# A change to a kernel

A Trainium2 kernel in Tile. Each change is traced through the code before it is run; then its result is given, and at the end why.

## The inputs

From the reference program:

~~~python
D_MODEL = 1024
BATCH = 1
SEQ = 1024
DEPTH = 2
N_MIXERS = 2
N_HEADS = 16
HEAD_DIM = D_MODEL // N_HEADS
CONV_WIDTH = 3
BRANCHES = ((128, 1), (512, 4), (2048, 16))
NUM_BUCKETS = 32
MAX_DISTANCE = 2048
D_FF = ((8 * D_MODEL // 3 + 255) // 256) * 256
EPS = 1e-6
NEG_INF = -1e30
kernel_name = "hybrid_shortconv_dilated_attn_swiglu"
_drawn_inputs = setup_inputs
def setup_inputs(seed: int = 0) -> dict:
    key = jax.random.key(seed)
    ks = jax.random.split(key, 14)
    n_conv = (DEPTH + 1) // 2
    n_attn = DEPTH // 2
    f32 = jnp.float32
    nrm = lambda k, shape, scale: jax.random.normal(k, shape, f32) * scale
    return {
        "x": nrm(ks[0], (BATCH, SEQ, D_MODEL), 1.0),
        "mix_norm": 1.0 + nrm(ks[1], (DEPTH, D_MODEL), 0.05),
        "ffn_norm": 1.0 + nrm(ks[2], (DEPTH, D_MODEL), 0.05),
        "final_norm": 1.0 + nrm(ks[3], (D_MODEL,), 0.05),
        "conv_w_in": nrm(ks[4], (n_conv, D_MODEL, 3 * D_MODEL), D_MODEL ** -0.5),
        "conv_kernel": nrm(ks[5], (n_conv, CONV_WIDTH, D_MODEL), CONV_WIDTH ** -0.5),
        "conv_w_out": nrm(ks[6], (n_conv, D_MODEL, D_MODEL), D_MODEL ** -0.5),
        "attn_w_qkv": nrm(ks[7], (n_attn, D_MODEL, 3 * D_MODEL), D_MODEL ** -0.5),
        "attn_w_out": nrm(ks[8], (n_attn, D_MODEL, D_MODEL), D_MODEL ** -0.5),
        "rel_bias": nrm(ks[9], (NUM_BUCKETS, N_HEADS), 0.2),
        "ffn_w_gate": nrm(ks[10], (DEPTH, D_MODEL, D_FF), D_MODEL ** -0.5),
        "ffn_w_up": nrm(ks[11], (DEPTH, D_MODEL, D_FF), D_MODEL ** -0.5),
        "ffn_w_down": nrm(ks[12], (DEPTH, D_FF, D_MODEL), D_FF ** -0.5),
    }
def setup_inputs(seed=0):
    import zlib
    import numpy as np
    out = dict(_drawn_inputs(seed))
    spreads = {}
    factors = {'rel_bias': 3.245}
    for name, (base, spread) in spreads.items():
        noise = np.random.default_rng([zlib.crc32(name.encode()), seed]).standard_normal(out[name].shape)
        drawn = base * np.exp(spread * noise) if base else spread * noise
        out[name] = __import__('jax').numpy.asarray(drawn.astype(out[name].dtype))
    for name, factor in factors.items():
        out[name] = (out[name] * factor).astype(out[name].dtype)
    return out
~~~

## The kernel

This version passes the check below. Parts that the changes do not touch are left out, as marked.

~~~python
import math
from itertools import chain
from contextlib import ExitStack
import numpy as np
import concourse.bass as bass
import concourse.tile as tile
from concourse import bass_isa, mybir
from concourse._compat import with_exitstack
F32 = mybir.dt.float32
F32R = mybir.dt.float32r
AF = mybir.ActivationFunctionType
ALU = mybir.AluOpType
PSUM = bass.MemoryType.PSUM
DRAM = bass.MemoryType.DRAM
S = 1024
# ... lines 16 to 18 left out
KT = D // 128
FT = DF // 128
HALF = 512
NPAIR = H // 2
EPS = 1e-6
NEG = -1e30
NBUCKET = 32
MAXDIST = 2048
WINOGRAD = (1, 2, 6, 5, 7, 3, 4)
DEEP, DEEPER = (2, 4), 10
def paired(pairs, chunk, tiles):
    order = [f for c in range(0, pairs, chunk) for a in range(2) for f in range(2 * c + a, 2 * (c + chunk), 2)]
    return order + list(range(2 * pairs, tiles))
# ... lines 32 to 38 stand in the diff
AO = 5
DEEP_ORDER = (1, 2, 5, 6, 7, 3, 4)
A1, E1 = 23, 31
A2, E2 = 95, 7
N1, N2 = A1 * E1, A2 * E2
L1 = 15 * A1 + 16
L2 = 3 * A2 + 64
G0 = N1
G3 = G0 + N2
NG = G3 + 64
def t5_bucket(dist):
    exact = NBUCKET // 2
    df = np.maximum(dist, 1).astype(np.float32)
# ... lines 52 to 72 left out
def trunk(ctx: ExitStack, tc: tile.TileContext, x, gains_in, cwi, ck, cwo, wqkv, wo, relb,
          wg, wu, wd, oneh, ident, out):
    nc = tc.nc
    consts = ctx.enter_context(tc.tile_pool(name="consts", bufs=1))
    pages = ctx.enter_context(tc.tile_pool(name="pages", bufs=1))
# ... lines 78 to 80 left out
    def page(name, dt=F32):
        return pages.tile([128, 1024], dt, name=name, tag="page", bufs=PAGES)
    scope = {}
    def half_page(name, dt=F32):
        return scope["pool"].tile([128, 512], dt, name=name, tag="half", bufs=scope["halves"])
    def bank():
        return psum.tile([128, 512], F32, name="bank", tag="bank")
    def half(h):
        return slice(h * HALF, (h + 1) * HALF)
# ... lines 90 to 92 left out
    ones = consts.tile([128, 128], F32)
# ... lines 94 to 97 left out
    def split(src, dst=None, eng=nc.vector):
        w = src.shape[1]
        if dst is None:
            if w <= HALF:
                t = page("w", F32R)
                dst = t[:, :w], t[:, HALF:HALF + w]
            else:
                dst = page("w_hi", F32R)[:, :w], page("w_lo", F32R)[:, :w]
        hi, lo = dst
        nc.scalar.activation(hi, src, AF.Copy)
        eng.tensor_tensor(out=lo, in0=src, in1=hi, op=ALU.subtract)
        return hi, lo
    raw_src, raw_tile, raw_state = [], {}, [0]
    ops, made, op_state = [], {}, [0, 0]
    combos, raw_base, sums_of = {}, {}, {}
    def load_raw(upto):
        while raw_state[0] < min(upto + 1, len(raw_src)):
            i = raw_state[0]
            raw_tile[i] = page("raw")
            nc.sync.dma_start(raw_tile[i][:, :raw_src[i].shape[1]], raw_src[i])
            raw_state[0] += 1
    def get_raw(i, ahead=2):
        load_raw(i + ahead)
        return raw_tile[i]
    def ensure(upto):
        while op_state[0] < min(upto + 1, len(ops)):
            key = ops[op_state[0] + 1][0] if op_state[0] + 1 < len(ops) else None
            if key in sums_of:
                sums_of.pop(key)()
            made[op_state[0]] = ops[op_state[0]][1]()
            op_state[0] += 1
    def take(key, ahead=1):
        i = op_state[1]
        assert ops[i][0] == key, (ops[i][0], key)
        ensure(i + ahead)
        op_state[1] += 1
        return made.pop(i)
    def add_slab(key, src):
        i = len(raw_src)
        raw_src.append(src)
        ops.append((key, lambda: split(get_raw(i)[:, :src.shape[1]])))
    def add_pair(u, rows, w, eng, upto, low=()):
        t = {}
        def combo(a, b, op):
            c = half_page("combo")[:, :w]
            eng.tensor_tensor(out=c, in0=a, in1=b, op=op)
            return c
        def raw(m, n, h):
            load_raw(upto(m))
            return raw_tile[rows[n]][:, h * w:h * w + w]
        def summed(m):
            if m not in t:
                if m == 7:
                    t[7] = combo(raw(7, 0, 0), raw(7, 1, 0), ALU.subtract)
                elif m == 3:
                    t[3] = combo(raw(3, 0, 1), t[6], ALU.subtract)
                else:
                    t[5] = combo(raw(6, 1, 0), raw(6, 1, 1), ALU.add)
                    t[6] = combo(t[5], raw(6, 0, 0), ALU.subtract)
            return t[m]
        def part(m):
            if m in (1, 2, 4):
                src = raw(m, *{1: (0, 0), 2: (0, 1), 4: (1, 1)}[m])
            else:
                src = summed(m) if m == 6 else (summed(m), t.pop(m))[0]
            return split(src, None, nc.vector)
        combos[u] = summed
        sums_of.update({("m", u, m): lambda m=m: summed(m) for m in (6, 7, 3)})
        return {m: (("m", u, m), lambda m=m: part(m)) for m in WINOGRAD}
    def add_deep(unit, key, u, rows, upto):
        sums, shared = {m: {} for m in DEEP}, {}
        def block(m, v, h):
            return raw_tile[rows[v][m // 4]][:, HALF + h * 256:HALF + h * 256 + 256]
        def sums_of(j, m):
            t, x = sums[m], lambda v, h: block(m, v, h)
            for i, a, b, op in ((5, (1, 0), (1, 1), ALU.add), (6, 5, (0, 0), ALU.subtract),
# ... lines 174 to 182 left out
        def part(i):
            load_raw(upto(i))
            w = page("w", F32R)
            return [split(source(m, i), (w[:, j * HALF:j * HALF + 256], w[:, j * HALF + 256:j * HALF + HALF]),
                          nc.vector)
                    for j, m in enumerate(DEEP)]
        def early(op):
            w = op()
            run(*[sums_of(j, m) for j, m in enumerate(DEEP)])
            return w
        name, op = unit[5]
        unit[5] = name, lambda: early(op)
        unit.update({DEEPER + i: (("deep", (key, u), i), lambda i=i: part(i)) for i in WINOGRAD})
# ... lines 196 to 206 stand in the diff
                deep = [(u + 1, DEEPER + i) for i in DEEP_ORDER]
                order += deep[:4] + [(u + 1, 3), deep[4]] + [(u + 2, 1)] * (u + 2 < nu) + deep[5:]
            return order
        for u in range(4, nu - 1):
            order += [(u, 6), (u, 5), (u, 7), (u + 1, 1), (u + 1, 2), (u, 4), (u, 3)]
        u = nu - 1
        return order + [(u, m) for m in (6, 5, 7, 4, 3)]
    def add_units(key, nu, column):
        units, slabs, base = [], {}, len(raw_src)
# ... lines 216 to 226 stand in the diff
                ahead = {m: 2 * u + 1 for m in WINOGRAD}
            else:
                ahead = {m: 2 * u + a for m, a in {1: 0 if u > 4 else 3, 6: 1, 5: 2, 7: 3, 3: 3}.items()}
            units.append(add_pair((key, u), [base + r for r in rows], HALF,
                                  nc.vector,
                                  lambda m, a=ahead: base + a[m],
                                  {0: (5, 4), 1: (2, 5, 4), 2: (1, 2)}.get(u, ()) if key == CONV else ()))
            if key != CONV and u > 4 and u % 2:
                add_deep(units[u], key, u, [[base + r - 2 * (1 - v) for r in rows] for v in range(2)],
                         lambda i, u=u: base + 2 * u + {1: 1, 2: 1, 3: 3, 4: 3}.get(i, 2))
        raw_src.extend(slabs[r] for r in range(2 * nu))
        ops.extend(units[u][m] for u, m in unit_order(nu, key == CONV))
    def add_down(key, w, pairs, chunk, last):
        for c in range(0, pairs, chunk):
            cols = slice(c * 256, (c + chunk) * 256)
            for n in range(0, KT, 4):
                r = len(raw_src)
                raw_src.extend(w[n + b][:, cols] for b in range(4))
                two = [add_pair((key, c, n + b), (r + b, r + b + 1), chunk * 128,
                                nc.vector,
                                lambda m, r=r: r + (3, 3, 6, 6, 4, 4, 5)[m - 1],
                                (1, 2, 6) if key == CONV and n == 0 else ()) for b in (0, 2)]
                ops.extend(t[m] for m in WINOGRAD for t in two)
        if key == CONV:
            for n in range(KT):
                add_slab(("co", 0, n), w[n][:, :CO * 128])
        for n in range(KT):
            add_slab(last + (n,), w[n][:, CO * 128 if key == CONV else pairs * 256:])
# ... lines 255 to 257 left out
    add_units(CONV, 3 * KT // 2, lambda u, n: cwi[(1, 2, 0)[u % 3] * KT + u // 3 * 2 + n])
    add_down(CONV, cwo, CONV_PAIRS, CONV_CHUNK, ("co", 1))
# ... lines 260 to 270 left out
    def product(w, ks, acts, banks):
        whi, wlo = w
        n = len(ks)
        for i, k in enumerate(ks):
            ahi, alo = acts[k]
            a = slice(i * 128, (i + 1) * 128)
            first, last = i == 0, i == n - 1
            for (c0, c1), b in banks.items():
                s = slice(c0, c1)
                b = b[:, :c1 - c0]
                nc.tensor.matmul(b, whi[:, a], ahi[:, s], start=first, stop=False)
# ... lines 282 to 284 left out
    def run(*gens):
        for _ in zip(*gens):
            pass
        for g in gens:
            for _ in g:
                pass
    HALVES = ((0, HALF), (HALF, S))
    def two_banks():
        return {c: bank() for c in HALVES}
# ... lines 294 to 297 left out
    X = [None] * KT
    class Norm:
        def __init__(self, gi):
            self.g = gi
            self.h = {}
            self.acc = self.rstd = None
# ... lines 304 to 310 left out
        def square(self, k, c0=0, c1=S, eng=nc.vector):
            s = slice(c0, c1)
            if self.acc is None:
                self.acc = page("acc")
                self.rstd = page("rstd")
            acc = self.acc
            if k == 0:
                nc.scalar.activation(acc[:, s], X[k][:, s], AF.Square)
                self.flush()
                return
            sq = page("sq")
            nc.scalar.activation(sq[:, s], X[k][:, s], AF.Square)
            self.flush()
            self.put_off = lambda: eng.tensor_tensor(out=acc[:, s], in0=acc[:, s], in1=sq[:, s], op=ALU.add)
        def add(self, k):
            hi, lo = page("h_hi", F32R), page("h_lo", F32R)
            nc.scalar.activation(hi, X[k], AF.Identity, scale=self.gain(k))
# ... lines 328 to 333 stand in the diff
                self.acc, self.rstd = page("acc"), page("rstd")
            acc = self.acc[:, s]
            if k == 1:
                self.odd = half_page("acc2")
            to = half_page("sq") if k > 1 else self.odd if k else acc
            nc.scalar.activation(to, X[k][:, s], AF.Square)
            if 1 < k < 6:
                nc.gpsimd.dma_start(out=(acc, self.odd)[k % 2], in_=to, accum_op=ALU.add)
            add = lambda t: nc.vector.tensor_tensor(out=acc, in0=acc, in1=t, op=ALU.add)
            if k == KT - 1:
                self.flush()
                add(self.odd)
                self.odd = None
            if k > 5:
                self.put_off = lambda: add(to)
        def stats(self, c0, c1):
# ... lines 350 to 352 left out
            b = bank()
            for t in range(nt):
                nc.tensor.matmul(b[:, t:t + 1], self.acc[:, c0 + 128 * t:c0 + 128 * t + 128], ones[:, 0:1],
# ... lines 356 to 368 left out
            for p0, n, diag in diags:
                b = bank()
                nc.tensor.matmul(b[:, :n], ones, diag[:, :n], start=True, stop=True)
                nc.scalar.activation(self.rstd[:, p0:p0 + n], b[:, :n], AF.Copy)
    def add_to_x(n, banks):
        for (c0, c1), b in banks.items():
            nc.vector.tensor_tensor(out=X[n][:, c0:c1], in0=X[n][:, c0:c1], in1=b[:, :c1 - c0], op=ALU.add)
    tables = dram.tile([H, G3], F32, name="tables")
    def bias_tables():
# ... lines 378 to 385 left out
        t = [page("t0"), page("t1")]
        for oh, (c0, c1) in zip(ohs, cols):
            w, g = c1 - c0, int(c0 >= G0)
            b = bank()
# ... lines 390 to 400 left out
        nc.vector.tensor_tensor(out=b2, in0=m, in1=d, op=ALU.add)
        nc.gpsimd.dma_start(tables[:, 0:G0], t[0][:H, :G0])
        nc.gpsimd.dma_start(tables[:, G0:G3], t[1][:H, :N2])
    class Strassen:
        def __init__(self, key, norm, nu, pairs, chunk, tiles, source):
            self.key, self.norm, self.nu, self.order = key, norm, nu, unit_order(nu, key == CONV)
            self.pairs, self.chunk, self.tiles, self.source = pairs, chunk, tiles, source
            self.b = {m: [None] * 4 for m in range(1, 8)}
            self.parts = {(q, m): dram.tile([128, HALF], F32, name=f"part_{key}_{q}_{m}")
                          for q in range(pairs) for m in range(1, 8)}
            self.plain = {f: dram.tile([128, S], F32, name=f"plain_{key}_{f}") for f in range(2 * pairs, tiles)}
            self.st, self.quads, self.hid, self.deep = {}, {}, {}, {}
            self.banks = set()
            self.ahead = 2
            self.slow = ((0, chunk - 1),)
        def page(self, m, k):
            p = page("b", F32R)
            self.b[m][k] = p[:, :HALF], p[:, HALF:]
            return self.b[m][k]
        def hi(self, m, k, t, eng=nc.vector):
            hi, lo = self.page(m, k)
            nc.scalar.activation(hi, t, AF.Copy)
            return lambda: eng.tensor_tensor(out=lo, in0=t, in1=hi, op=ALU.subtract)
        def mm(self, u, m, b, start=False, ahead=None):
            hi, lo = take(("m", (self.key,) + u, m), ahead or self.ahead)
# ... lines 426 to 435 left out
        def add(self, t, b):
            nc.vector.tensor_tensor(out=t, in0=t, in1=b, op=ALU.add)
            return t
        def bank(self):
            b = bank()
            self.banks.add(b.tensor.name)
            return b
        def fresh(self, v, name):
            return half_page(name) if v.tensor.name in self.banks else v
        def first(self, u):
            d = self.st[u]
            if "q" in d:
                self.add(d["u1"], d.pop("q"))
            return d["u1"]
        def products(self, filled, hooks={}):
            for n, (u, m) in enumerate(self.order):
                d = self.st.setdefault(u, {})
                if m > DEEPER:
                    self.deeper(u, m - DEEPER)
                elif self.key != CONV and u > 3:
# ... lines 456 to 461 left out
        def whole(self, u, m, d):
            if m == 1:
                d["p"] = self.bank()
            elif m in (2, 5):
                d["q" if m == 2 else "r"] = self.bank()
            self.mm((u,), m, d["q" if m == 2 else "r" if m in (5, 3) else "p"], m in (1, 2, 5))
            if m in (1, 6, 7):
                d[{1: "u1", 6: "u2", 7: "u3"}[m]] = self.save(d["p"])
            if (u, m) == (0, 6):
                self.first(0)
            if m == 4:
                self.out(u, (1, 0), d.pop("p"))
            elif m == 3:
# ... lines 475 to 482 stand in the diff
            if m == 1:
                d["p"] = self.bank()
            elif m == 5:
                d["r"] = self.bank()
            b = d["r" if m in (5, 3) else "p"]
            self.mm((u,), m, b, m in (1, 5), 3 if u % 2 and m == 7 else None)
            if m in (1, 6, 7):
                d[{1: "u1", 6: "u2", 7: "u3"}[m]] = self.save(b)
            elif m == 3:
                self.out(u, (0, 1), self.add(d.pop("u2"), d.pop("r")))
            if m in (5, 7) and "u3" in d and "r" in d:
                t = half_page("c22")
                nc.vector.tensor_tensor(out=t, in0=d["u3"], in1=d["r"], op=ALU.add)
                self.out(u, (1, 1), t)
        def deeper(self, u, i):
            ws = take(("deep", (self.key, u), i), 3)
            n = len(self.deep[DEEP[0]][i])
            for m, (hi, lo), to in zip(DEEP, ws, ("u1", "u3")):
                d = self.st[u].setdefault(m, {})
                if i in (1, 2, 5):
                    d[{1: "p", 2: "q", 5: "r"}[i]] = bank()[:, :256]
# ... lines 504 to 510 left out
                t = self.st[u - 1 + (i in (5, 7, 4))][to]
                self.add(t[:, 256:] if i in (6, 5, 7, 3) else t[:, :256], b)
            if i == WINOGRAD[-1]:
                for c, to in (((0, 0), "u1"), ((1, 0), "u3")):
                    for v in (u - 1, u):
                        self.out(v, c, self.st[v][to])
                del self.st[u - 1], self.st[u]
        def deepen(self, m):
# ... lines 519 to 521 left out
            def whole(h, c):
                t = half_page("deep")
                for k in range(2):
                    pool(t[:, k * 256:k * 256 + 256], *quarter(2 * h + k, c), ALU.add)
                return t
            def parts(t, place):
                if place == "b":
                    to = [quarter(k, 1) for k in range(2)]
                else:
                    if place == "page":
                        w = page("t", F32R)
                        hi, lo = w[:, :HALF], w[:, HALF:]
                    else:
                        hi, lo = half_page("t", F32R), half_page("t", F32R)
                    to = [[x[:, k * 256:k * 256 + 256] for x in (hi, lo)] for k in range(2)]
                    split(t, (hi, lo))
                    return to
                for k in range(2):
                    split(t[:, k * 256:k * 256 + 256], to[k])
                return to
# ... lines 542 to 555 left out
            d[6] = parts(t2, "half" if m == 2 else "page")
            yield
            d[7] = parts(t3, "page")
            yield
            d[4] = parts(t4, "half" if m == 2 else "page")
            while self.now <= self.order.index((3, m)):
                yield
            d[5] = parts(t1, "b")
        def store(self, q, c, g):
            if q >= self.pairs:
                nc.gpsimd.dma_start(self.plain[2 * q + c[0]][:, half(c[1])], g)
# ... lines 567 to 581 left out
            make(6, t[7], b11, ALU.add)
# ... lines 583 to 587 left out
        def load_x(self, *ns):
            for n in ns:
                X[n] = page("x")
                nc.sync.dma_start(X[n], self.source[n])
        def feed(self, c):
            tiles = None
            for m in WINOGRAD + (None,):
# ... lines 595 to 608 left out
        def feed_last(self, fs=None):
            for f in fs or self.plain:
                t = page("hin")
# ... lines 612 to 614 left out
        def down(self, c, n, feed):
            p, r = {}, {}
            later = {2: (1,), 6: (3,), 5: (4,), 7: (6,), 3: (5,), 4: (7,)}
            def add(n, h, b):
                nc.vector.tensor_tensor(out=X[n][:, half(h)], in0=X[n][:, half(h)], in1=b, op=ALU.add)
            for m in WINOGRAD:
                for k in (n, n + 2):
                    if m == 1:
                        p[k] = bank()
                    if m == 5:
                        r[k] = bank()
                    b = bank() if m == 2 else r[k] if m in (3, 5) else p[k]
                    self.mm((c, k), m, b, m in (1, 2, 5), 4)
                    add(k + (m in (5, 7, 4)), int(m in (6, 5, 7, 3)), b)
                next(feed, None)
                if c == n == 0:
                    self.load_x(*later.get(m, ()))
# ... lines 632 to 636 left out
        def at(self, u, m):
            return self.base + self.order.index((u, m))
        def run(self, start, hooks={}):
            self.base = op_state[1]
            last = self.nu - 1
            def filled(n):
                start(n)
                if self.key != CONV:
                    self.now = n + 1
                    i = self.order.index((3, 4))
                    if n == i - 10:
                        prep.append(self.deepen(2))
                    if n == i - 1:
                        prep.append(self.deepen(4))
                    for p in prep:
                        next(p, None)
                if self.key == CONV:
                    self.below(n, last)
                else:
                    if self.order[n][0] == last and n >= self.at(last, DEEPER + 6) - self.base:
                        next(feed, None)
                    if self.order[n] == (last, DEEPER + 7):
                        self.load_x(0, 2)
                        ensure(self.at(last, DEEPER + 4) + 4)
                self.idle(n)
            prep = []
            if self.key == CONV:
# ... lines 664 to 670 left out
                feed = self.feed(c + self.chunk) if c + self.chunk < self.pairs else self.feed_last()
                self.down(c, 4, feed)
            run(feed)
    class Conv(Strassen):
        def __init__(self, norm):
            super().__init__(CONV, norm, 3 * KT // 2, CONV_PAIRS, CONV_CHUNK, KT, x)
            self.c, self.g, self.y, self.waiting = {}, {}, {}, []
            self.ready = False
            self.low = self.halved(range(CO))
        def operand(self, m, k, n, t):
            hi, lo = self.page(m, k)
            nc.scalar.activation(hi, t, AF.Identity, scale=self.norm.gain(n))
# ... lines 683 to 689 stand in the diff
            for k in range(4):
                self.operand(1, k, k, X[k][:, a])
            yield
            for k in range(4):
                self.operand(2, k, 4 + k, X[4 + k][:, a])
            yield
# ... lines 696 to 703 stand in the diff
                stt(t2[k], X[k][:, a], gain(k), t3[k], op0=ALU.mult, op1=ALU.add)
                nxt = self.hi(6, k, t2[k])
                if lo:
                    lo()
                lo = nxt
                if k == 1:
                    yield
            lo()
            yield
            los = [self.hi(7, k, t3[k]) for k in range(4)]
            for lo in los:
                lo()
            yield
            for k in range(4):
                eng = nc.vector
                eng.tensor_tensor(out=X[k][:, b], in0=X[k][:, b], in1=X[k][:, a], op=ALU.subtract)
# ... lines 720 to 732 left out
        def pad(self, t, h):
            p = scope["pool"].tile([128, 64], F32, name="pad", tag="pad", bufs=4)
# ... lines 735 to 738 left out
        def conv(self, t, j, h):
# ... lines 740 to 745 left out
            for i, w in ((1, 32), (0, 64)):
                for o, a in ((y[:, w:], g[:, :HALF - w]), (y[:, :w], p[:, 64 - w:])):
                    nc.vector.scalar_tensor_tensor(o, a, tap(i), o, op0=ALU.mult, op1=ALU.add)
            eng = nc.vector
            eng.tensor_tensor(out=y, in0=y, in1=self.norm.rstd[:, half(h)], op=ALU.mult)
            self.y[t, h] = y
            yield 4
        def work(self, u, c, v):
            q, part = divmod(u, 3)
            t, h = c
            if part == 0:
                self.c[c] = self.fresh(v, "c")
                nc.vector.tensor_tensor(out=self.c[c], in0=v, in1=self.norm.acc[:, half(h)], op=ALU.mult)
                yield 1
            elif part == 1:
# ... lines 761 to 763 left out
                if h == 0:
                    yield from self.conv(t, 2 * q + t, 0)
                if (t, 0) in self.g and (t, 1) in self.g:
                    yield from self.conv(t, 2 * q + t, 1)
            else:
# ... lines 769 to 771 left out
                for _ in self.store(q, c, y):
                    yield 0
        def step(self, upto):
            while self.waiting and (upto is None or upto > 0):
                cost = next(self.waiting[0], None)
                if cost is None:
                    self.waiting.pop(0)
                elif upto is not None:
# ... lines 780 to 785 left out
        def halved(self, fs):
            raw = {}
            for f in list(fs) + [None]:
                if f is not None:
                    raw[f] = page("hin")
# ... lines 791 to 795 left out
        def below(self, n, last):
            if self.order[n][0] == last and n >= self.at(last, 2) - self.base:
                ensure(self.base + n + 2)
                next(self.low, None)
            if self.order[n] == (last, 7):
                self.load_x(0, 1)
                ensure(self.at(last, 3) + 2)
        def first_tiles(self):
            run(self.low)
            upper = self.halved(range(CO, KT))
            for n in range(KT):
# ... lines 807 to 812 left out
                if n >= 3:
                    next(upper, None)
            run(upper)
            for f in range(CO):
                del self.plain[f]
        def out(self, u, c, v):
            self.waiting.append(self.work(u, c, v))
        def mix(self, group1):
            norm = self.norm
            prep = self.operands()
            stats = norm.stats(0, S)
            late = [(k, h) for h in range(2) for k in range(4, KT)]
            def start(n):
# ... lines 826 to 868 stand in the diff
                nc.scalar.activation(norm.acc, norm.rstd, AF.Square)
                self.ready = True
            self.base = op_state[1]
# ... lines 872 to 878 stand in the diff
        def __init__(self, i, norm):
            super().__init__(i, norm, FT, FFN_PAIRS, FFN_CHUNK, FT, spill)
            self.f, self.xg, self.xd, self.gate = {}, {}, {}, {}
        def scaled(self, n, h, t, x=None):
            rstd = self.norm.rstd[:, half(h)]
            if x is None:
                nc.vector.scalar_tensor_tensor(t, X[n][:, half(h)], self.norm.gain(n), rstd, op0=ALU.mult, op1=ALU.mult)
            else:
                nc.vector.tensor_tensor(out=t, in0=x, in1=rstd, op=ALU.mult)
            return t
        def first_half(self):
            lo = None
# ... lines 891 to 899 left out
        def gained(self, n):
            t = X[n][:, half(0)]
            scale = (self.norm.gain(n), less[:, self.norm.g, n:n + 1])[n < 4]
            nc.scalar.activation(t, X[n][:, half(1)], AF.Identity, scale=scale)
            self.xg[n] = t
            if n > 3:
                self.xd[n - 4] = self.xg[n - 4]
                nc.gpsimd.dma_start(out=self.xd[n - 4], in_=t, accum_op=ALU.add)
        def second_half(self):
            tt = lambda out, a, b, op: nc.vector.tensor_tensor(out=out, in0=a, in1=b, op=op)
            rstd = self.norm.rstd[:, half(1)]
            t3, h, f = self.xd, {k: self.xg[4 + k] for k in range(4)}, self.f
            t2 = {k: X[4 + k][:, half(1)] for k in range(4)}
            low7, low = [], None
            for k in range(4):
                tt(t3[k], t3[k], rstd, ALU.mult)
                low7.append(self.hi(7, k, t3[k]))
            for k in range(4):
                tt(t2[k], t3[k], f[k], ALU.add)
# ... lines 919 to 931 left out
            for k in range(4):
                tt(h[k], h[k], rstd, ALU.mult)
# ... lines 934 to 955 left out
        def feed_forward(self, stats, last_step, after, final=None):
            prep = []
            def start(n):
                if n == 0:
                    last_step()
                    for m in (6, 7):
                        combos[self.key, 1](m)
                    ensure(self.at(3, 1))
                elif n == 1:
                    next(stats)
                    ensure(self.at(0, 6))
                elif n == 2:
                    run(stats)
                    prep.append(self.second_half())
                    next(prep[0])
                    nc.scalar.activation(scratch, eps, AF.Silu)
                    ensure(self.at(1, 6))
                elif n == 4:
                    ensure(self.at(1, 7))
                elif n in (5, 7, 8, 9, 11):
                    next(prep[0], None)
# ... lines 977 to 984 left out
    def by_columns(key, ks, acts, pieces, each, between, wide=4, ahead=1, added=lambda i, n: None):
        w = {}
        for i, piece in enumerate(pieces):
            for n in range(KT):
                if i == n == 0:
                    w.update({m: take(key + (m,)) for m in range(wide)})
                    ensure(op_state[1] + ahead)
                    banks = {m: {piece: bank()} for m in range(wide)}
                    run(*[product(w[m], ks, acts, banks[m]) for m in banks])
                elif i or n >= wide:
                    if i == 0:
                        w[n] = take(key + (n,), min(ahead, KT - 1 - n) or 1)
                    banks = {n: {piece: bank()}}
# ... lines 998 to 1003 left out
    def into_ffn(i, norm):
# ... lines 1005 to 1007 left out
        def step(k):
            next(pre[0], None)
            sw.gained(k)
        def group1(key, ks, acts):
            def added(j, n):
                if j == 0 and n > 3:
                    if n + 2 < KT:
                        ensure(op_state[1] + 1)
                    ensure(first_op + n - 4)
                elif j and n < 2:
                    ensure(first_op + n + 4)
            def between(j, n):
                nc.scalar.dma_start(spill[n][:, half(j)], X[n][:, half(j)])
                if j == 0:
# ... lines 1022 to 1027 left out
                    elif n == KT - 1:
# ... lines 1029 to 1031 left out
                elif n == 0:
                    pre.append(norm.stats(0, HALF))
                    next(pre[0])
                    for m in (6, 7):
                        combos[i, 0](m)
# ... lines 1037 to 1047 left out
        return sw, group1, norm.stats(HALF, S), last_step
    def load_bias(h):
        t = scope["pool"].tile([128, L1 + L2], F32, name="bias", tag="bias", bufs=2)
# ... lines 1051 to 1058 left out
    def blk(j):
        return (j // 4) * HALF + (j % 4) * 8
    def attention(norm):
        KS, KC, QS, wv = {}, {}, {}, []
        qlo = [scope["pool"].tile([128, S], F32R, name=f"ql{a}") for a in range(2)]
        for a in range(2):
            nc.gpsimd.memset(qlo[a][64 - 64 * a:128 - 64 * a].bitcast(F32), 0.0)
        vx = scope["pool"].tile([128, 16, 192], F32, name="vx", tag="vx", bufs=1)
# ... lines 1067 to 1070 left out
        def qkv(p, first=False):
            parts[p] = {}
            held = []
            def evacuate(part, h, b):
                rstd = norm.rstd[:, half(h)]
                t = parts[p][part, h] = half_page("kq")
                if part == 1:
                    nc.vector.tensor_tensor(out=by_time(t), in0=by_residue(b), in1=by_residue(rstd), op=ALU.mult)
                else:
                    nc.vector.scalar_tensor_tensor(t, b, 0.125, rstd, op0=ALU.mult, op1=ALU.mult)
            stats = None
            for part in (1, 0):
                w = take(("qkv", p, part), 2 - part)
                for h in range(2):
                    b = bank()
                    yield from product(w, range(KT), norm.h, {HALVES[h]: b})
                    held.append((part, h, b))
                    if first and (part, h) in ((0, 0), (0, 1)):
                        stats = stats or norm.stats(0, S)
                        next(stats, None)
                    if not first or (part, h) == (0, 1):
# ... lines 1092 to 1095 left out
            if first:
                yield from value_tiles(0, 0)
            n = p - 1
            if first or n < NPAIR - 2:
                yield from value_tiles(0 if first else n // 2 + 1, 1 if first else n % 2)
        def value_tiles(g, j):
            if j == 0:
                wv[:] = [take(("v", g, i), 1) for i in range(2)]
            v = page("v")
# ... lines 1105 to 1155 left out
        def scores(p, a, st):
# ... lines 1157 to 1188 left out
            for j in range(0, 8, 2):
# ... lines 1190 to 1205 left out
                if j == 2:
                    nc.vector.tensor_tensor(out=m[:, :HALF], in0=lf[:, :HALF], in1=ld[:, :HALF], op=ALU.max)
# ... lines 1208 to 1210 left out
            nc.vector.tensor_tensor(out=m[:, HALF:], in0=m[:, HALF:], in1=ld[:, HALF:], op=ALU.max)
            nc.vector.tensor_tensor(out=m[:, HALF:], in0=m[:, HALF:], in1=lp[:, HALF:], op=ALU.max)
            mb = page("mb")
            st["mb"] = mb
            nc.gpsimd.partition_all_reduce(mb, m, 128, bass_isa.ReduceOp.max)
            yield
        def softmax(st):
            lf, lh, ld, lp, mb = (st[n] for n in ("lf", "lh", "ld", "lp", "mb"))
            for dst, m in ((lf, mb), (lh, mb[:, HALF:]), (ld, mb),
                           (view(lp, 8, [[32, 16], [1, 24]]), view(mb, 8, [[32, 16], [1, 24]])),
                           (lp[:, HALF:], mb[:, HALF:])):
# ... lines 1222 to 1224 left out
        def values(p, a, st):
            lf, lh, ld, lp = (st[n] for n in ("lf", "lh", "ld", "lp"))
            acc = [bank(), bank()]
            kd = [[128, 4], [1, 32]]
            b1 = [[32, 16], [1, 8]]
            def mm(ih, off, dims, u, rhs, first=False, last=False):
                nc.tensor.matmul(view(acc[ih], off, dims), vx[:, u, 64 * a:64 * a + 128], rhs,
                                 start=first, stop=last)
            for ih in range(2):
                for r4 in range(4):
                    mm(ih, r4 * 32, kd, 8 + r4, view(lf, ih * HALF + r4 * 32, kd), first=r4 == 0)
# ... lines 1236 to 1247 left out
            o, z = st["o"], st["z"]
            n0 = slice(64 * a, 64 * a + 64)
            z0 = slice(64 - 64 * a, 128 - 64 * a)
            for ih in range(2):
                s = slice(ih * HALF, (ih + 1) * HALF)
                nc.scalar.activation(z[n0, s], acc[ih][z0], AF.Copy)
                nc.scalar.activation(o[n0, s], acc[ih][n0], AF.Copy)
            yield
        def finish(p):
            o, z = OZ.pop(p)
            if p < NPAIR - 1:
# ... lines 1259 to 1261 left out
                zc = scope["pool"].tile([128, 16], F32, name="zc", tag="zc", bufs=2)
# ... lines 1263 to 1272 left out
            wide = lambda t: bass.AP(t.tensor, t.offset, [[HALF, 2], [1, HALF]])
            thin = lambda t: bass.AP(t.tensor, t.offset, [[8, 128], [1, 8]])
            nc.gpsimd.dma_start(wide(zd), z[0:65:64, HALF:])
            zc = scope["pool"].tile([128, 8], F32, name="zl", tag="zl", bufs=1)
            nc.gpsimd.dma_start(zc, thin(zd))
            acts[p] = page("o_hi", F32R), page("o_lo", F32R)
# ... lines 1279 to 1281 left out
            def parts(h):
                split(o[:, half(h)], [t[:, half(h)] for t in acts[p]])
# ... lines 1284 to 1289 left out
            def rest():
                scaled(HALF, S)
# ... lines 1292 to 1296 left out
            nc.gpsimd.dma_start(z[:, HALF:], bass.AP(rd.tensor, rd.offset, [[HALF, 2], [0, 64], [1, HALF]]))
# ... lines 1298 to 1305 left out
        def slot(n, dense, ndense, late=0, hook=iter(())):
            def other(k):
                for _ in range(k):
                    next(dense, None)
# ... lines 1310 to 1317 left out
            if n:
                q, b = divmod(n - 1, 2)
                if b == 0:
                    OZ[q] = page("o"), page("z")
# ... lines 1322 to 1328 left out
            if a == 0 and n and not late:
                other(1)
                used += 1
            for i in range(8):
                next(sc, None)
                next(pv, None)
                next(pv, None)
                if i >= late and i % 2 == 0:
# ... lines 1337 to 1347 left out
            for i in range(8):
                if a == 1 and i == 2:
                    attended()
                if a == 1 or i < FIN0 or i > SOFT:
                    next(extra, None)
# ... lines 1353 to 1358 left out
                if i >= SOFT:
                    next(hook, None)
                other(left * (i + 1) // 8 - left * i // 8)
            run(extra)
        def load_attended(ps):
            raw = {p: page("oin") for p in ps}
# ... lines 1365 to 1369 left out
        def out_product(g, ps, acts):
            for n in range(KT):
                w = take(("ao", g, n))
                X[n] = page("x")
                nc.sync.dma_start(X[n], spill[n])
                for c in HALVES:
                    b = bank()
# ... lines 1377 to 1383 left out
        for i, _ in enumerate(qkv(0, first=True)):
            if i == 4 * (KT + 1) - 1:
                later = split_kq(0)
            next(later, None)
        run(later)
        live = {}
        ahead_ao = [k for k, f in ops].index(("ao", 1, AO_WIDE - 1))
        for p in range(NPAIR):
# ... lines 1392 to 1394 left out
            elif not last:
                done = load_attended(range(AO))
                first = {}
                def halves():
                    for q, t in done.items():
                        first[q] = split(t)
                        yield
                dense = chain(qkv(p + 1), out_product(0, range(AO), first))
            hook = halves() if p == NPAIR - 2 else iter(())
# ... lines 1404 to 1409 left out
        ensure(ahead_ao)
# ... lines 1411 to 1414 left out
    def load_first():
        for n in range(KT):
            X[n] = page("x")
        for i in range(5):
            raw_tile[i] = page("raw")
        raw_state[0] = 5
        half_of = lambda t, src, h: nc.sync.dma_start(t[:, half(h)], src[:, half(h)])
        raw = lambda i, h: half_of(raw_tile[i], raw_src[i], h)
        raw(0, 0)
        for n in range(4):
            half_of(X[n], x[n], 0)
        raw(2, 0)
        raw(0, 1)
        for n in range(4, KT):
            half_of(X[n], x[n], 0)
        raw(2, 1)
        raw(3, 0)
        raw(3, 1)
# ... lines 1433 to 1449 stand in the diff
        norm = Norm(1)
        tab = bias_tables()
        def after(n):
            norm.add(n)
            if n in (0, 2):
                next(tab, None)
        sw.feed_forward(*rest, after)
    with tc.tile_pool(name="second", bufs=1) as scope["pool"]:
# ... lines 1458 to 1464 stand in the diff
        def final(key, ks, hid):
            pieces = ((0, HALF), (HALF, 768), (768, S))
            sums, scale = [], []
            def each(n, c):
                s = slice(*c)
                if norm.acc is None:
                    norm.acc, norm.rstd = page("acc"), page("rstd")
                if n == 0:
                    nc.scalar.activation(norm.acc[:, s], X[n][:, s], AF.Square)
                else:
                    sq = page("sq")
                    nc.scalar.activation(sq[:, s], X[n][:, s], AF.Square)
                    sums.append((sq, s))
                nc.scalar.activation(X[n][:, s], X[n][:, s], AF.Identity, scale=norm.gain(n))
            def add_squares(keep=0):
                while len(sums) > keep:
                    sq, s = sums.pop(0)
                    nc.vector.tensor_tensor(out=norm.acc[:, s], in0=norm.acc[:, s], in1=sq[:, s], op=ALU.add)
            def scaled(i, n, rstd):
                s = slice(*pieces[i])
                nc.vector.tensor_tensor(out=X[n][:, s], in0=X[n][:, s], in1=rstd, op=ALU.mult)
                (nc.sync, nc.scalar)[n % 2].dma_start(out[n][:, s], X[n][:, s])
            def some(k):
                for _ in range(min(k, len(scale))):
                    scaled(*scale.pop(0))
            def squared_sum(i, extra=None):
                c0, c1 = pieces[i]
                nt = (c1 - c0) // 128
                b = bank()
                for t in range(nt):
                    cols = slice(c0 + 128 * t, c0 + 128 * t + 128)
                    nc.tensor.matmul(b[:, t:t + 1], norm.acc[:, cols], ones[:, 0:1], start=True, stop=extra is None)
                    if extra is not None:
                        nc.tensor.matmul(b[:, t:t + 1], extra[:, cols], ones[:, 0:1], start=False, stop=True)
# ... lines 1499 to 1506 left out
            def spread(diag):
                b = bank()
                w = diag.shape[1]
                nc.tensor.matmul(b[:, :w], ones, diag, start=True, stop=True)
                return b[:, :w]
            diags = []
            def between(i, n):
# ... lines 1514 to 1518 left out
                elif i and n == 3:
                    s = slice(*pieces[i - 1])
                    nc.scalar.activation(norm.rstd[:, s], spread(diags.pop()), AF.Copy)
                    scale.extend((i - 1, k, norm.rstd[:, s]) for k in range(KT))
# ... lines 1523 to 1531 left out
            rstd = spread(diag)
            for n in range(KT):
                scaled(last, n, rstd)
        sw.feed_forward(*rest, None, final)
def layouts(i):
# ... lines 1537 to 1539 left out
    def rows(w, pairs, chunk):
# ... lines 1541 to 1547 left out
    return dict(
# ... lines 1549 to 1551 left out
        conv_w_out=rows(i["conv_w_out"][0], CONV_PAIRS, CONV_CHUNK),
# ... lines 1553 to 1557 left out
        ffn_w_down=np.stack([rows(w, FFN_PAIRS, FFN_CHUNK) for w in i["ffn_w_down"]]),
# ... lines 1559 to 1576 left out
~~~

## The check

Each version is built for the chip and then run in the instruction-level simulator with its race detector on. The run must end, and the outputs must be finite and agree with the reference within bounds. A version can fail by a data race, a semaphore race, a deadlock, NaN or inf, wrong values, a read of memory that it has not written, or a refusal by the build. The simulator fills memory that was never written with NaN and refuses most reads of bytes that still belong to an earlier tile. Tile gives a tile its slot at its first write; tiles of one tag take their slots in the order in which the code first writes them, while other ready work may be reordered; a deadlock over slots is found when the kernel is built.

## Change 1, to the kernel above

~~~diff
--- before.py
+++ after.py
@@ -32,7 +32,7 @@
 FFN_PAIRS, FFN_CHUNK = 9, 3
 CONV_PAIRS, CONV_CHUNK, CO = 0, 1, 4
 CONV = "conv"
-PAGES = 41
+PAGES = 38
 SOFT = 4
 FIN0 = 2
 AO_WIDE = 5
@@ -196,11 +196,11 @@
     def unit_order(nu, conv):
         order = [(0, 1), (1, 1), (0, 2), (1, 2), (2, 1), (2, 2), (3, 1)]
         if conv:
-            order += [(0, 6), (1, 6), (3, 2)] + [(u, m) for m in (7, 5, 4, 3) for u in (0, 1)]
+            order += [(3, 2), (4, 1), (4, 2)] + [(u, m) for m in (6, 7, 5, 4, 3) for u in (0, 1)]
             order += [(2, 6), (2, 5), (2, 7)]
         else:
             order += [(3, 2)] + [(u, m) for m in (6, 7, 4, 5, 3) for u in (0, 1)] + [(2, 6), (2, 5), (2, 7)]
-        order += [(3, 6), (2, 4), (2, 3), (3, 5), (3, 7), (4, 1)] + [(4, 2)] * conv + [(3, 4), (3, 3)]
+        order += [(3, 6), (2, 4), (2, 3), (3, 5), (3, 7)] + [(4, 1)] * (not conv) + [(3, 4), (3, 3)]
         if not conv:
             for u in range(4, nu, 2):
                 order += [(u, 6), (u, 5), (u, 7), (u + 1, 1), (u, 3), (u + 1, 6), (u + 1, 5), (u + 1, 7)]
@@ -216,11 +216,16 @@
         raw_base[key] = base
         for u in range(nu):
             rows = ((0, 1), (2, 5), (3, 6), (4, 7))[u] if u < 4 else (2 * u, 2 * u + 1)
+            if key == CONV and u < 5:
+                rows = ((0, 1), (2, 6), (3, 7), (4, 8), (5, 9))[u]
             for n in range(2):
                 slabs[rows[n]] = column(u, n)
             if u < 4 or key == CONV:
                 a = ((2, 5), (3, 7), (4, 7), (4, 9))[u] if u < 4 else (2 * u + 3, 2 * u + 3)
                 ahead = {m: a[m > 2] for m in WINOGRAD}
+                if key == CONV and u < 5:
+                    a = ((2, 6), (3, 8), (4, 9), (5, 9), (5, 11))[u]
+                    ahead = {m: a[m > 2] for m in WINOGRAD}
                 if key != CONV and u < 2:
                     ahead = ({1: 2, 2: 3, 6: 4, 7: 5, 4: 5, 5: 5, 3: 5}, {1: 3, 2: 4, 6: 5, 7: 5, 4: 6, 5: 6, 3: 7})[u]
             elif u % 2:
@@ -328,6 +333,21 @@
             nc.vector.scalar_tensor_tensor(lo, X[k], self.gain(k), hi, op0=ALU.mult, op1=ALU.subtract)
             self.h[k] = (hi, lo)
             self.square(k)
+        def summed(self, k, h):
+            s = half(h)
+            if self.acc is None:
+                self.acc, self.rstd, self.odd, self.sq = page("acc"), page("rstd"), page("acc2"), None
+            to = (self.acc, self.odd)[k % 2][:, s]
+            if k < 2:
+                nc.scalar.activation(to, X[k][:, s], AF.Square)
+                return
+            self.sq = page("sq") if k % 2 == 0 else self.sq
+            sq = self.sq[:, half(k % 2)]
+            nc.scalar.activation(sq, X[k][:, s], AF.Square)
+            nc.gpsimd.dma_start(out=to, in_=sq, accum_op=ALU.add)
+        def joined(self):
+            nc.vector.tensor_tensor(out=self.acc, in0=self.acc, in1=self.odd, op=ALU.add)
+            self.odd = self.sq = None
         def chained(self, k, c0, c1):
             s = slice(c0, c1)
             if self.acc is None:
@@ -475,8 +495,8 @@
                 self.out(u, (0, 1), self.add(d.pop("u2"), d.pop("r")))
             elif m in (5, 7) and "u3" in d and "r" in d:
                 self.out(u, (1, 1), self.add(d.pop("u3"), d["r"]))
-            if m == 2 and u > 3 or (u, m) == (0, 4):
-                for x in (u,) if u else range(4):
+            if m == 2 and u > 4 or (u, m) in ((0, 4), (3, 7)):
+                for x in {0: range(4), 3: (4,) * (self.key == CONV)}.get(u, (u,)):
                     self.out(x, (0, 0), self.first(x))
                     del self.st[x]["u1"]
         def shallow(self, u, m, d):
@@ -683,7 +703,7 @@
             nc.vector.scalar_tensor_tensor(lo, t, self.norm.gain(n), hi, op0=ALU.mult, op1=ALU.subtract)
         def squares(self, ns, h):
             for n in ns:
-                self.norm.square(n, h * HALF, h * HALF + HALF, eng=nc.vector)
+                self.norm.summed(n, h)
         def operands(self):
             gain, stt = self.norm.gain, nc.vector.scalar_tensor_tensor
             a, b = half(0), half(1)
@@ -696,8 +716,6 @@
             t3, t2 = [half_page("t3") for k in range(4)], [half_page("t2") for k in range(4)]
             for k in range(4):
                 nc.scalar.activation(t3[k], X[k][:, b], AF.Identity, scale=gain(k))
-            for m in (6, 7, 3):
-                combos[CONV, 0](m)
             lo = None
             for k in range(4):
                 stt(t3[k], X[4 + k][:, b], gain(4 + k), t3[k], op0=ALU.mult, op1=ALU.subtract)
@@ -826,43 +844,48 @@
                 if n == 0:
                     next(prep)
                     ensure(self.at(2, 2))
+                    self.squares(range(4), 0)
                 elif n == 1:
                     next(prep)
                 elif n == 2:
-                    ensure(self.at(3, 1))
+                    self.first(0)
                     next(prep)
                 elif n == 3:
+                    self.first(1)
+                    ensure(self.at(3, 2))
+                    combos[CONV, 0](6)
+                    ensure(self.at(4, 2))
+                elif n == 4:
                     ensure(self.at(0, 6))
                     combos[CONV, 1](6)
-                    combos[CONV, 1](7)
-                    next(prep)
                     ensure(self.at(1, 6))
                     self.squares(range(4), 1)
-                elif n == 4:
-                    ensure(self.at(0, 7))
+                elif n == 5:
+                    next(prep)
                     next(prep)
                 elif n == 7:
                     ensure(self.at(1, 7))
+                    self.first(2)
+                elif n == 8:
                     next(prep)
                     ensure(self.at(1, 5))
-                elif n == 8:
+                elif n == 9:
+                    self.first(3)
+                    self.first(4)
                     next(prep)
                     ensure(self.at(1, 4))
                 elif n == 11:
-                    self.first(1)
                     next(prep, None)
                     ensure(self.at(1, 3))
                 elif n == 18:
                     self.ahead = 3
-                for _ in range({7: 1, 9: 2, 11: 2, 12: 3}.get(n, 0)):
+                if n > 9 and late:
                     k, h = late.pop(0)
                     self.squares((k,), h)
                     if h:
                         X[k] = None
             def gather():
-                for u in range(1, 4):
-                    if "q" in self.st[u]:
-                        self.first(u)
+                norm.joined()
                 next(stats)
             def spread():
                 run(stats)
@@ -872,7 +895,6 @@
             ensure(self.at(0, 1))
             next(prep)
             ensure(self.at(0, 2))
-            self.squares(range(4), 0)
             self.run(start, {(2, 6): gather, (2, 7): spread})
             group1("co", self.plain, self.hid)
     class Swiglu(Strassen):
@@ -1433,17 +1455,20 @@
         for k in range(4):
             half_of(X[k], x[k], 1)
             half_of(X[4 + k], x[4 + k], 1)
-        nc.sync.dma_start(raw_tile[4], raw_src[4])
-        nc.sync.dma_start(raw_tile[1], raw_src[1])
+        for i in (4, 1):
+            nc.sync.dma_start(raw_tile[i], raw_src[i])
+    nc.vector.memset(ones, 1.0)
     load_first()
     nc.gpsimd.dma_start(taps, ck)
     nc.gpsimd.dma_start(eye, ident)
-    nc.vector.memset(ones, 1.0)
+    warm = bank()
+    for _ in range(10):
+        nc.tensor.matmul(warm[:, :128], ones, ones, start=True, stop=True)
     nc.vector.memset(eps, EPS)
     nc.vector.memset(zcol, 0.0)
     last_part = []
     with tc.tile_pool(name="first", bufs=1) as scope["pool"]:
-        scope["halves"] = 20
+        scope["halves"] = 26
         conv = Conv(Norm(0))
         sw, group1, *rest = into_ffn(0, Norm(2))
         conv.mix(group1)
@@ -1458,7 +1483,7 @@
         scope["halves"] = 8
         acts = attention(norm)
     with tc.tile_pool(name="third", bufs=1) as scope["pool"]:
-        scope["halves"] = 20
+        scope["halves"] = 26
         sw, group1, *rest = into_ffn(1, Norm(3))
         group1("ao", range(AO, 8), acts)
         norm = Norm(4)
~~~

### Trace

1. The diff, in order:
- `PAGES` goes from 41 to 38 (tag "page", 4 KiB slots).
- The conv `unit_order` puts (3,2), (4,1), (4,2) before (0,6) and interleaves 6, 7, 5, 4, 3 of units 0 and 1.
- Conv slab rows become (0,1), (2,6), (3,7), (4,8), (5,9), with new load-ahead limits.
- `Norm.summed` and `joined` are new: pages acc, acc2 and sq, with accumulating DMAs.
- `whole` emits unit 4's (0,0) at (3,7).
- `squares` calls `summed`, and one early `combos` loop is gone.
- `mix` gets a new `start` schedule.
- `ones` is set earlier, and ten warm matmuls write a new bank.
- `halves` goes from 20 to 26 in pools "first" and "third".

2. Space. The old total is 41*4 + 20*2 = 204 KiB and the new one is 38*4 + 26*2 = 204 KiB. Pool "second" keeps 8 halves and loses 12 KiB of pages. The sum does not grow.

3. Conv order. Positions are 0 (0,1), 1 (1,1), 2 (0,2), 3 (1,2), 4 (2,1), 5 (2,2), 6 (3,1), 7 (3,2), 8 (4,1), 9 (4,2), 10 (0,6), 11 (1,6), 12 (0,7), 13 (1,7), 14 (0,5), 15 (1,5), 16 (0,4), 17 (1,4), 18 (0,3), 19 (1,3), 20 (2,6). Unit 4 continues with 6, 5, 7, 4, 3 in the unchanged loop. Every (u, m) occurs once.

4. Rows. They cover 0 to 9 once, and unit 5 starts at 10. Limits for m > 2 are 6, 8, 9, 9, 11, against highest rows 1, 6, 7, 8, 9. For m of 1 and 2 only row 0 of a unit is read: slabs 0, 2, 3, 4, 5 under limits 2, 3, 4, 5, 5. `load_first` fills slabs 0 to 4. No slab is read before its load.

5. Squares. `summed` for k = 0 and 1 writes acc and odd by Square, for h = 0 at n == 0 and for h = 1 at n == 4. Then k = 2, 4, 6 accumulate into acc and 3, 5, 7 into odd. Calls always go even then odd, so `self.sq` exists and each half of it is written before its DMA. The accumulate is issued from GpSimd, which the Trainium skill's DMA page requires. Several accumulates into one destination need completion waits, and Tile draws those from tile accesses. `late` has eight entries, popped at n = 10 to 17, before `joined` at position 20. X[0..3] half 1 is squared at n == 4, before the in-place subtraction of n == 5. The values hold.

6. Operand steps. Old calls to `next(prep)` in `start` were at 0, 1, 2, 3, 4, 7, 8, 11; new ones are at 0, 1, 2, 5, 5, 8, 9, 11. Both make eight. Operand 6 is ready after n == 2, operand 7 after n == 5, and the last after n == 11, ahead of the product at 14.

7. Banks. `first(0)` at 2, `first(1)` at 3, `first(2)` at 7, and `first(3)` and `first(4)` at 9 each follow their q product and free q. At position 9 the live banks are p0 to p4 plus q3 and q4, which is seven. At position 15 they are p0 to p4, r0 and r1, again seven. The warm bank is not held at these positions. The warm matmul reads `ones` after its memset; fp32 operands and a 128-column output in PSUM are legal.

8. Outputs. At (0,4) units 0 to 3 have u1 and q added. At (3,7) unit 4 has u1. Unit 5 onwards uses `m == 2 and u > 4`. For Swiglu the (3,7) tuple is empty. FIFO order in `waiting` keeps unit 3's c before unit 4's g. This closes.

9. Page slots: do 38 suffice at n == 11? The holders follow.
- `self.page(m, k)` takes one page for each of 4 k and each m, and `mm` reads them for all 12 units. Seven operands make 28 pages, 24 of them before the last four. Lines 720 to 732, which fill the last operands, are left out; the printed `page`, `hi` and `operand` give one page each.
- X[4] to X[7] are still owed squares of half 1, at n = 14 to 17: 4 pages.
- acc and odd live at least until `joined`: 2 pages. `rstd` has no write yet and holds no slot.
- Raw slabs: unit 1's (1,6) and its combos call `load_raw(base + 8)`, so slabs up to 8 are loaded by now. Units 2, 3 and 4 still need 3, 7, 4, 8 and 5 for their m = 6 and later: 5 pages.

10. Sum for the completed operand set: 28 + 4 + 2 + 5 = 39, above 38, before any w page. `ensure(self.at(1, 3))` then reaches key (2,6) as the next op, and `summed(6)` of unit 2 loads up to slab 9. That makes 40 pages held plus one for w.

11. Could any of these be freed out of order? Weights already split can leave through ready matmuls, and slab 2 can leave through a combo in the separate "half" tag. X[4..7] need squares for k = 6 and for h = 1, which write fresh "sq" pages first written later in the same tag. Slabs 7 and 8 have later splits, each writing a "w" page, also later in the tag, and slabs 3, 4 and 5 have later combos, which come behind such pages in the code. acc and odd wait for the same sq pages. The b pages wait for units 2 to 11, whose w pages come later. Every release lies behind a page write that itself waits for a slot, so the wait is circular.

12. The same count on the passing version: rows (3,6), (4,7) leave 4 slabs, acc is the only sum page, X is 4 and b is 28. That is 37 of 41, leaving four for w and sq. It fits, so the method agrees with the old constant. The change adds slab 5, slab 9 and odd, and takes three slots away: 40 of 38.

13. Half tag. t2 and t3 take 8, u1 of five units takes 5, and combos and u2/u3 of two units take more, not all at the same time. A full count needs the left-out lines of `save`, and the page tag runs out regardless.

14. Weighing. Rows, sums, operand order, banks and outputs all hold. The shortage of page slots near n == 11 follows from the code order on every schedule, and would be found when the kernel is built. The remaining doubt is the left-out part of `operands`, which could reuse memory for the last operands. The forecast is a deadlock over slots of tag "page".

Verdict before the run: it deadlocks (chance of passing: 27 in 100).

### Result

The version deadlocked.

~~~text
DeadlockException: Deadlock detected!
Tile w_545 (needed by I-546, InstActivation from kernel.py::107) is waiting for a slot of tag 'page' of pool 'pages' (bufs=38); all of that tag's slots are held by acc2_304, acc_302, b_248, b_251, b_254, b_257, b_281, b_284, b_287, b_290, b_341, b_345, b_364, b_369, b_458, b_460, b_462, b_464, b_526, b_529, b_532, b_535, raw_123, raw_124, raw_125, raw_126, raw_127, raw_387, raw_395, raw_422, raw_424, w_504, w_507, w_542, x_119, x_120, x_121, x_122.
If the tiles on a line above must be live at the same time, raise bufs= for their tag or give some of them another tag.
  line 1595, in kernel: with tile.TileContext(nc) as tc:
~~~

## Why change 1 failed

Another version passed the same check. Against the failing version:

~~~diff
--- before.py
+++ after.py
@@ -32,7 +32,7 @@
 FFN_PAIRS, FFN_CHUNK = 9, 3
 CONV_PAIRS, CONV_CHUNK, CO = 0, 1, 4
 CONV = "conv"
-PAGES = 38
+PAGES = 41
 SOFT = 4
 FIN0 = 2
 AO_WIDE = 5
@@ -224,7 +224,7 @@
                 a = ((2, 5), (3, 7), (4, 7), (4, 9))[u] if u < 4 else (2 * u + 3, 2 * u + 3)
                 ahead = {m: a[m > 2] for m in WINOGRAD}
                 if key == CONV and u < 5:
-                    a = ((2, 6), (3, 8), (4, 9), (5, 9), (5, 11))[u]
+                    a = ((2, 6), (3, 7), (4, 8), (5, 9), (5, 11))[u]
                     ahead = {m: a[m > 2] for m in WINOGRAD}
                 if key != CONV and u < 2:
                     ahead = ({1: 2, 2: 3, 6: 4, 7: 5, 4: 5, 5: 5, 3: 5}, {1: 3, 2: 4, 6: 5, 7: 5, 4: 6, 5: 6, 3: 7})[u]
@@ -860,21 +860,22 @@
                     combos[CONV, 1](6)
                     ensure(self.at(1, 6))
                     self.squares(range(4), 1)
-                elif n == 5:
+                elif n == 7:
                     next(prep)
-                    next(prep)
-                elif n == 7:
+                elif n == 8:
                     ensure(self.at(1, 7))
                     self.first(2)
-                elif n == 8:
+                elif n == 9:
+                    self.first(3)
+                    next(prep)
+                    self.first(4)
+                elif n == 10:
                     next(prep)
                     ensure(self.at(1, 5))
-                elif n == 9:
-                    self.first(3)
-                    self.first(4)
+                elif n == 12:
                     next(prep)
                     ensure(self.at(1, 4))
-                elif n == 11:
+                elif n == 14:
                     next(prep, None)
                     ensure(self.at(1, 3))
                 elif n == 18:
@@ -1468,7 +1469,7 @@
     nc.vector.memset(zcol, 0.0)
     last_part = []
     with tc.tile_pool(name="first", bufs=1) as scope["pool"]:
-        scope["halves"] = 26
+        scope["halves"] = 20
         conv = Conv(Norm(0))
         sw, group1, *rest = into_ffn(0, Norm(2))
         conv.mix(group1)
@@ -1483,7 +1484,7 @@
         scope["halves"] = 8
         acts = attention(norm)
     with tc.tile_pool(name="third", bufs=1) as scope["pool"]:
-        scope["halves"] = 26
+        scope["halves"] = 20
         sw, group1, *rest = into_ffn(1, Norm(3))
         group1("ao", range(AO, 8), acts)
         norm = Norm(4)
~~~

The message lists all 38 slots of tag 'page': 20 `b`, 9 `raw`, 4 `x`, 3 `w`, `acc` and `acc2`. `w_545` needs a 39th. By code order this is likely at `n == 8`, where `next(prep)` fills the fifth operand set (`b_526` to `b_535`). Then `ensure(self.at(1, 5))` makes weights for (0,5) and (1,5), likely `w_542` and `w_545`.

The nine raws match slabs 0 to 8. Unit 1's limit `(3, 8)` loads slab 8. Slabs 0 and 1 are still owed to (0,3) and (0,4), slabs 2 and 6 to (1,3) and (1,4), and the rest to units 2 to 4. X[4] to X[7] await late squares, and `summed` adds the page `acc2`. Meanwhile `PAGES` fell from 41 to 38. Which later write blocks each release is not named.

The repair restores 41 slots, cuts the limits to `(3, 7)` and `(4, 8)`, and moves operand 7 to `n == 7` and the fifth set to `n == 10`, so fewer pages overlap. Halves return to 20 to pay for the pages: 41*4 + 20*2 = 204 KiB. This cures the shortage; which of these edits would suffice alone is not run. The deciding rule: under `tc.manual_schedule()` each engine keeps the code order, so a page write that waits for a slot holds up the later work on its engine that would free one.

On a chip. The build stops while the instructions are being ordered, so no program exists and nothing reaches a chip.

The trace in hindsight. The forecast was right. Steps 9 to 11 decided it: the pages run out in the conv operand phase.

Step 9: "5 pages" counts only the slabs that units 2 to 4 need at `n == 11`. The count was taken too late: at the stop nine are held, since slabs 0, 1, 2 and 6 still serve units 0 and 1.

Step 10: "39, above 38" counts 28 operand pages at `n == 11`, but the stop comes with 20, likely at `n == 8`, before slab 9 or the last two sets. The true sum is 20 + 9 + 4 + 2 + 3 = 38.

Step 12's "37 of 41" is taken at the same late point, so it does not show that the method finds the peak: it leaves out the slabs that units 0 and 1 hold earlier. Step 14 repeats the late place, "near n == 11".

Step 9 leaned on left-out lines for the last operands. The X and `acc`/`acc2` counts were right. The step 14 doubt about memory reuse in `operands` is settled for the fifth set by the message, which lists its pages `b_526` to `b_535`; the last two sets come after the stop.

To carry over. When a change cuts a tag's slots and also lengthens load-ahead or moves operand production, count the tag's live tiles at each `ensure`, including every slab that a later product of an unfinished unit still reads.
